# A change to a kernel

A Trainium2 kernel in Tile. Each change is traced through the code before it is run; then its result is given, and at the end why.

## The inputs

From the reference program:

~~~python
D_MODEL = 2048
BATCH = 1
SEQ = 256
DEPTH = 1
DEC_BATCH = 1
DEC_SEQ = 64
PAST_LEN = 512
CHUNK = 64
N_META = 16
META_PAD = (-N_META) % CHUNK
CONV_K = 4
EPS = 1e-6
SSD_D_INNER = D_MODEL
SSD_HEAD_DIM = 64
SSD_HEADS = SSD_D_INNER // SSD_HEAD_DIM
SSD_GROUPS = 4
SSD_HPG = SSD_HEADS // SSD_GROUPS
SSD_STATE = 128
SSD_CONV_CH = SSD_D_INNER + 2 * SSD_GROUPS * SSD_STATE
GDN_HEADS = 16
GDN_HEAD_DIM = D_MODEL // GDN_HEADS
GDN_WIDTH = GDN_HEADS * GDN_HEAD_DIM
GDN_CONV_CH = 3 * GDN_WIDTH
MIX_WIDTH = SSD_D_INNER + GDN_WIDTH
D_FF = 4 * D_MODEL
SPLITS = (SSD_D_INNER, SSD_CONV_CH, SSD_HEADS, GDN_CONV_CH, GDN_WIDTH, GDN_HEADS, GDN_HEADS, D_MODEL, D_MODEL)
IN_COLS = sum(SPLITS)
SPLIT_IDX = tuple(int(v) for v in np.cumsum(SPLITS)[:-1])
kernel_name = "hybrid_ssd_gdn_streaming_step"
_first_inputs = setup_inputs
_narrow_inputs = setup_inputs
~~~

The reference program's inputs, by name, type and shape:

~~~text
x_prompt: float32 [1, 256, 2048]
x_sample: float32 [1, 64, 2048]
state_ssd_conv: float32 [1, 1, 3, 3072]
state_ssd: float32 [1, 1, 32, 64, 128]
state_gdn_conv: float32 [1, 1, 3, 6144]
state_gdn: float32 [1, 1, 16, 128, 128]
meta_tokens: float32 [16, 2048]
norm_mix_w: float32 [1, 2048]
w_in: float32 [1, 2048, 17472]
ssd_conv_w: float32 [1, 4, 3072]
ssd_conv_b: float32 [1, 3072]
ssd_dt_bias: float32 [1, 32]
ssd_a_log: float32 [1, 32]
ssd_d: float32 [1, 32]
ssd_norm_w: float32 [1, 2048]
gdn_conv_w: float32 [1, 4, 6144]
gdn_dt_bias: float32 [1, 16]
gdn_a_log: float32 [1, 16]
gdn_norm_w: float32 [1, 128]
w_out: float32 [1, 4096, 2048]
norm_mlp_w: float32 [1, 2048]
w_up: float32 [1, 2048, 8192]
w_down: float32 [1, 8192, 2048]
norm_f_w: float32 [2048]
~~~

## The kernel

This version passes the check below. Parts that the changes do not touch are left out, as marked.

~~~python
from contextlib import ExitStack
import concourse.bass as bass
import concourse.tile as tile
from concourse import mybir
from concourse.masks import make_identity
from concourse._compat import with_exitstack
F32 = mybir.dt.float32
F32R = mybir.dt.float32r
AF = mybir.ActivationFunctionType
ALU = mybir.AluOpType
AX = mybir.AxisListType
P = 128
D = 2048
KD = D // P
NMETA = 16
NPR = 256
NSA = 64
NLATE = NMETA - 4
NT = NMETA + NPR + NSA
NO = NPR + NSA
DFF = 4 * D
EPS = 1e-6
NEG = -1e30
BS = 32
C_ZA, C_X, C_B, C_C, C_DT = 0, 2048, 4096, 4608, 5120
C_Q, C_K, C_V, C_ZB = 5152, 7200, 9248, 11296
C_BETA, C_A, C_GA, C_GB = 13344, 13360, 13376, 15424
CH_LO = (0, 80, 208)
CH_N = (80, 128, 128)
L_LO = (16, 80, 208)
L_N = (64, 128, 128)
X_N = (96, 128, 128)
O_LO = (0, 64, 192)
@with_exitstack
def tile_hybrid_step(ctx: ExitStack, tc: tile.TileContext, i: dict, o: dict):
    nc = tc.nc
    PSUM = bass.MemoryType.PSUM
    const = ctx.enter_context(tc.tile_pool(name="const", bufs=1))
    keep = ctx.enter_context(tc.tile_pool(name="keep", bufs=1))
    wpool = ctx.enter_context(tc.tile_pool(name="wpool", bufs=2))
    dpool = ctx.enter_context(tc.tile_pool(name="dpool", bufs=1, space=bass.MemoryType.DRAM))
    psb = ctx.enter_context(tc.tile_pool(name="psb", bufs=4, space=PSUM))
    pss = ctx.enter_context(tc.tile_pool(name="pss", bufs=4, space=PSUM))
    def scr(name):
        return pss.tile([P, 512], F32, tag="sc", name=name)
    def mm(out, lhsT, rhs, start=True, stop=True, **kw):
        nc.tensor.matmul(out, lhsT=lhsT, rhs=rhs, start=start, stop=stop, **kw)
    def act(out, in_, func=AF.Copy, **kw):
        nc.scalar.activation(out=out, in_=in_, func=func, **kw)
    def tt(eng, out, a, b, op):
        eng.tensor_tensor(out=out, in0=a, in1=b, op=op)
    def stt(out, a, s, b, op0, op1):
        nc.vector.scalar_tensor_tensor(out=out, in0=a, scalar=s, in1=b, op0=op0, op1=op1)
    V, G = nc.vector, nc.gpsimd
    MUL, ADD, SUB = ALU.mult, ALU.add, ALU.subtract
    ctx.enter_context(tc.manual_schedule(engines={mybir.EngineType.PE}))
    ident = const.tile([P, P], F32, name="ident")
    make_identity(nc, ident)
    ones = const.tile([P, P], F32, name="ones")
    G.memset(ones, 1.0)
    half_pow = const.tile([P, 4], F32, name="half_pow")
    G.memset(half_pow, 0.5)
    nhalf_pow = const.tile([P, 4], F32, name="nhalf_pow")
    G.memset(nhalf_pow, -0.5)
    def transp(out, in_):
        n = in_.shape[0]
        nc.tensor.transpose(out, in_, ident[:n, :n])
    tri = const.tile([P, P], F32, name="tri")
    trib = const.tile([P, P], F32, name="trib")
    def masks():
        G.affine_select(out=tri, in_=ones, pattern=[[1, P]], compare_op=ALU.is_ge, fill=0.0, base=0, channel_multiplier=-1)
        G.tensor_copy(trib, tri)
        G.memset(trib[:64, 64:], 0.0)
    def new_u(name):
        return (keep.tile([P, KD, NT], F32R, tag="uh", name=name + "h"),
                keep.tile([P, KD, NT], F32R, tag="ul", name=name + "l"))
    uh, ul = new_u("u")
    acc = keep.tile([P, KD, NO], F32, name="acc")
    par = const.tile([P, 73], F32, name="par")
    cwa = const.tile([P, 4, 24], F32, name="cwa")
    cwb = const.tile([P, 4, 48], F32, name="cwb")
    sta = const.tile([P, 3, 24], F32, name="sta")
    stb = const.tile([P, 3, 48], F32, name="stb")
    dvec = const.tile([P, 16], F32, name="dvec")
    cso = const.tile([P, 6, 72], F32, name="cso")
    acs = const.tile([P, 3, 48], F32, name="acs")
    wdec = const.tile([P, 3, 48], F32, name="wdec")
    wd = const.tile([P, 3, 32], F32, name="wd")
    dt = const.tile([P, 3, 32], F32, name="dt")
    beta = const.tile([P, 3, 16], F32, name="beta")
    neg_eg = const.tile([P, 3, 16], F32, name="neg_eg")
    etot = const.tile([P, 3, 48], F32, name="etot")
    NM, SN, NP_, CB_, GN = 0, 16, 32, 48, 72
    rowd = dpool.tile([2, 48, NT], F32, name="rowd")
    xTd = dpool.tile([KD, P, NO], F32, name="xTd")
    hAd = dpool.tile([KD, P, NO], F32, name="hAd")
    DG = P * P + P
    aD = [dpool.tile([3, 4, DG], F32, name=f"aD{n}") for n in range(2)]
    uD = [dpool.tile([3, 4, DG], F32, name=f"uD{n}") for n in range(2)]
    uTD = [dpool.tile([3, 4, P // BS, BS, BS], F32, name=f"uTD{n}") for n in range(2)]
    def whole(t, c, n=P):
        return t[c, :, :P * P].rearrange("h (s t) -> s h t", t=P)[:n, :, :n]
    def diag(t):
        r = t.rearrange("c h (b r) -> (c h b) r", r=BS * P + BS)
        return r[:, :BS * P].rearrange("q (s t) -> q s t", t=P)[:, :, :BS]
    win, wout, wup, wdn = i["w_in"][0], i["w_out"][0], i["w_up"][0], i["w_down"][0]
    NQ = 4
    stream, raws, split = [], {}, {}
    def plan(srcs, nk):
        for c in range(nk // 4):
            stream.append([(c0, w[c * 512:(c + 1) * 512, :]) for c0, w in srcs])
    def plan_proj(c0):
        plan([(0, win[:, c0:c0 + 256])], KD)
    def plan_out(r0):
        for b in range(8):
            plan([(0, wout[r0:r0 + 512, b * 256:(b + 1) * 256])], 4)
    def plan_ssd(g):
        for b in range(2):
            plan_proj(C_X + g * 512 + b * 256)
        plan([(0, win[:, C_B + g * P:C_B + (g + 1) * P]), (P, win[:, C_C + g * P:C_C + (g + 1) * P])], KD)
        for b in range(2):
            plan_proj(C_ZA + g * 512 + b * 256)
    def plan_gdn(g):
        for c0 in (C_K, C_Q, C_V, C_ZB):
            for b in range(2):
                plan_proj(c0 + g * 512 + b * 256)
    plan_ssd(0)
    plan_ssd(1)
# ... lines 129 to 146 left out
    for q in range(NQ):
        for b in range(8):
            plan([(0, wup[:, q * 2048 + b * 256:q * 2048 + (b + 1) * 256])], KD)
        for b in range(8):
            plan([(0, wdn[q * 2048:(q + 1) * 2048, b * 256:(b + 1) * 256])], 16)
    def wload(n):
        if n >= len(stream) or n in raws:
            return
        raw = wpool.tile([P, 4, 256], F32, tag="raw", name="raw", bufs=3)
        for c0, src in stream[n]:
            nc.sync.dma_start(raw[:, :, c0:c0 + src.shape[1]], src.rearrange("(k p) c -> p k c", p=P))
        raws[n] = raw
    def wsplit(n):
        if n >= len(stream) or n in split:
            return
        wload(n)
        hi = wpool.tile([P, 4, 256], F32R, tag="hi", name="hi", bufs=3)
        act(hi, raws[n])
        lo = wpool.tile([P, 4, 256], F32R, tag="lo", name="lo", bufs=3)
        tt(G if n == 3 else V, lo, raws[n], hi.bitcast(F32), SUB)
        split[n] = hi, lo
    used, hold = [0], [len(stream)]
    def block(nk, mov, n0s, n1):
        pt = [psb.tile([P, 512], F32, tag="big", name="pbig") for _ in range(2)]
        nch = nk // 4
        for c in range(nch):
            n = used[0]
            used[0] += 1
            wload(n + 3)
            for m in range(n, n + 3):
                if m < hold[0]:
                    wsplit(m)
            hi, lo = split[n]
            order = [(j, k) for k in range(4) for j in range(2)] if n < KD // 4 else [(j, k) for j in range(2) for k in range(4)]
            for j, k in order:
                n0, w = n0s[j], slice(j * P, (j + 1) * P)
                ps = pt[j][:, :n1 - n0]
                xh, xl = mov(c * 4 + k)
                first, last = c == 0 and k == 0, c == nch - 1 and k == 3
                mm(ps, hi[:, k, w], xh[:, n0:n1], first, False)
                rest = ((hi, xl), (lo, xh))[::-1 if n < KD // 4 else 1]
                for m, (a, x) in enumerate(rest):
                    mm(ps, a[:, k, w], x[:, n0:n1], False, last and m == 1)
                if not (last and j):
                    yield 3 * (n1 - n0 + 5) / 2400.0
        return pt
    def run(main, side=None):
        t = 0.0
        for w in main:
            t -= w
            while side is not None and t <= 0.0:
                d = next(side, None)
                if d is None:
                    side = None
                else:
                    t = max(t, -0.5) + d
        for _ in side or ():
            pass
    def umov(k):
        return uh[:, k, :], ul[:, k, :]
    def proj(n0=0, n1=None):
        return (yield from block(KD, umov, (n0, n0 if n1 is None else n1), NT))
    front = ctx.enter_context(ExitStack())
    start = ExitStack()
    fpool = front.enter_context(tc.tile_pool(name="fpool", bufs=1))
    NPRE, NC_, LAG = 2, 4, 8
    pre = [fpool.tile([P, 6 + NT], F32, name=f"pre{n}") for n in range(NPRE)]
# ... lines 214 to 216 left out
    cpool = front.enter_context(tc.tile_pool(name="cpool", bufs=1))
    sp0 = start.enter_context(tc.tile_pool(name="sp0", bufs=1))
    blk = sp0.tile([P, P], F32, name="blk")
    halfm = sp0.tile([P, 2, P], F32, name="halfm")
    tok = sp0.tile([P, 3, 64], F32, name="tok")
    zero = sp0.tile([P, 4 * DG // P], F32, name="zero")
# ... lines 223 to 229 left out
    for t in (tok, zero, acs):
        G.memset(t, 0.0)
    xctx = ExitStack()
    xp = xctx.enter_context(tc.tile_pool(name="xp", bufs=1))
    xs = []
    segs = [[(0, "meta", 0, 16), (16, "pr", 0, 96)], [(0, "pr", 96, 112)], [(0, "pr", 208, 48), (48, "sa", 0, 64)]]
    src = {"meta": i["meta_tokens"], "pr": i["x_prompt"][0], "sa": i["x_sample"][0]}
    def load_x(n):
        for p0, s, r0, nr in segs[n]:
            nc.sync.dma_start(xs[n][p0:p0 + nr, :], src[s][r0:r0 + nr, :])
    for n in range(3):
        xs.append(xp.tile([112, D], F32, name=f"x{n}"))
    load_x(0)
    load_x(1)
    prow = sp0.tile([73, P], F32, name="prow")
    for r0, name, nr in ((NM, "norm_mix_w", 16), (SN, "ssd_norm_w", 16), (NP_, "norm_mlp_w", 16), (CB_, "ssd_conv_b", 24), (GN, "gdn_norm_w", 1)):
        nc.sync.dma_start(prow[r0:r0 + nr, :], i[name][0].rearrange("(t c) -> t c", c=P))
    load_x(2)
    warm = sp0.tile([P, 1], F32, name="warm")
    act(warm, ones[:, 0:1], AF.Square)
    def load_cols(dst, row, n):
        ps = scr("pcol")
        transp(ps[:, :n], row[:n, :])
        V.tensor_copy(dst, ps[:, :n])
    xT = [cpool.tile([P, 4, NT], F32, tag=t, name="xT", bufs=b) for t, b in (("q", 2), ("k", 2), ("v", 1))]
    xT.append(sp0.tile([P, 4, NT], F32, name="xT3"))
    junk = acc.rearrange("p k n -> p (k n)")[:112, :]
    ssx = sp0.tile([112, 4], F32, name="ssx")
    rsx = sp0.tile([112, 3], F32, name="rsx")
    dgx = sp0.tile([112, 3, 112], F32, name="dgx")
    rbx = sp0.tile([P, NT], F32, name="rbx")
    HD = D // 2
    def sumsq(f, x, d0, n):
        d = junk[:, d0:d0 + x.shape[1]]
        if f is act:
            act(d, x, AF.Square, accum_out=ssx[:, n:n + 1])
        else:
            V.scalar_tensor_tensor(out=d, in0=x, scalar=1.0, in1=x, op0=MUL, op1=MUL, accum_out=ssx[:, n:n + 1])
    def flip(n, k):
        ps = scr("pu").rearrange("p (k t) -> p k t", k=4)[:, :, :112]
        for m in range(4):
            transp(ps[:, m, :], xs[n][:, (k + m) * P:(k + m + 1) * P])
        return xT[k // 4][:, :, n * 112:(n + 1) * 112], ps
    def root(n):
        r = rsx[:, n:n + 1]
        V.tensor_scalar(out=r, in0=ssx[:, n:n + 1], scalar1=1.0 / D, scalar2=EPS, op0=MUL, op1=ADD)
        tt(G, r, r, nhalf_pow[:112, 0:1], ALU.pow)
    def spread_d(n):
        V.tensor_scalar(out=dgx[:, n, :], in0=ident[:112, :112], scalar1=rsx[:, n:n + 1], scalar2=None, op0=MUL)
    manual = ExitStack()
    manual.enter_context(tc.manual_schedule())
    pw_ = scr("pwarm")
    for n in range(8):
        mm(pw_[:, :P], ident, ident)
    prx = psb.tile([P, 512], F32, tag="big", name="prx")
    sumsq(act, xs[0], 0, 0)
    for k in range(0, KD, 4):
        (V.tensor_copy if k < 8 else act)(*flip(0, k))
    root(0)
    sumsq(V, xs[1], D, 1)
    for k in range(0, KD, 4):
        act(*flip(1, k))
    root(1)
    load_cols(par, prow, 73)
    for n in range(3):
        wload(n)
    sumsq(act, xs[2][:, :HD], 0, 2)
    sumsq(V, xs[2][:, HD:], D, 3)
    tt(V, ssx[:, 2:3], ssx[:, 2:3], ssx[:, 3:4], ADD)
    root(2)
    spread_d(0)
    spread_d(1)
    act(*flip(2, 0))
    late = [flip(2, k) for k in (4, 8, 12)]
    spread_d(2)
    wsplit(0)
    for n in range(3):
        mm(prx[:, n * 112:(n + 1) * 112], ones[:112, :], dgx[:, n, :])
    act(rbx, prx[:, :NT])
    for a in late:
        act(*a)
    xctx.close()
    sp = start.enter_context(tc.tile_pool(name="sp", bufs=1))
    ut = {}
    def u_scale(k):
        ut[k] = sp0.tile([P, NT], F32, tag="ut", name="ut", bufs=6)
        tt(G if k % 2 else V, ut[k], xT[k // 4][:, k % 4, :], rbx, MUL)
    def u_split(k):
        t, w = ut.pop(k), par[:, NM + k:NM + k + 1]
        act(uh[:, k, :], t, AF.Copy, scale=w)
        stt(ul[:, k, :], t, w, uh[:, k, :].bitcast(F32), MUL, SUB)
    def ctile(tag, name, bufs):
        return cpool.tile([P, 4, NT], F32, tag=tag, name=name, bufs=bufs)
    def ftile(name):
        return fpool.tile([P, 340], F32, tag="c", name=name, bufs=NC_)[:, :NO]
    def conv(ps, ti, w, ct, bias, st, dst, n0=0):
        t = pre[npre[0] % NPRE]
        npre[0] += 1
        act(t[:, 3 + n0:275], ps[:, 0:272 - n0])
        act(t[:, 278:342], ps[:, 272 - n0:336 - n0])
        G.tensor_copy(t[:, 275:278], st)
        G.tensor_copy(cso[:, 0:3, ti], t[:, 272:275])
        G.tensor_copy(cso[:, 3:6, ti], t[:, 339:342])
        c = fpool.tile([P, 340], F32, tag="c", name="c", bufs=NC_)
        if bias is None:
            act(c[:, n0:339], t[:, n0:339], AF.Copy, scale=w[:, 0, ct:ct + 1])
        else:
            act(c[:, n0:339], t[:, n0:339], AF.Identity, scale=w[:, 0, ct:ct + 1], bias=bias)
        for k in range(1, 4):
            stt(c[:, n0:339], t[:, n0 + k:k + 339], w[:, k, ct:ct + 1], c[:, n0:339], MUL, ADD)
        m0 = NMETA if n0 else 0
        act(dst[:, m0:272], c[:, m0:272], AF.Silu)
        act(dst[:, 272:336], c[:, 275:339], AF.Silu)
    def conv_a(ps, ct, dst, n0=0):
        conv(ps, ct, cwa, ct, par[:, CB_ + ct:CB_ + ct + 1], sta[:, :, ct], dst, n0)
    def conv_b(ps, ct, dst, n0=0):
        conv(ps, 24 + ct, cwb, ct, None, stb[:, :, ct], dst, n0)
    def proj_ssd(g):
        x4 = ctile("q", "x4", 2)
        bc = ctile("k", "bc", 2)
        z4 = cpool.tile([P, 4, NO], F32, tag="z", name="z4", bufs=1)
        for b in range(2):
            pt = yield from proj()
            for j in range(2):
                conv_a(pt[j], g * 4 + b * 2 + j, x4[:, b * 2 + j, :])
        pt = yield from proj(0, NLATE)
        conv_a(pt[0], 16 + g, bc[:, 0, :])
        conv_a(pt[1], 20 + g, bc[:, 1, :], NLATE)
        for b in range(2):
            pt = yield from proj(NMETA)
            for j in range(2):
                act(z4[:, b * 2 + j, :], pt[j][:, :NO], AF.Silu)
        return x4, bc, z4
    def proj_gdn(g):
        ts = [ctile("q", "q4", 2), ctile("k", "k4", 2), ctile("v", "v4", 1)]
        z4 = cpool.tile([P, 4, NO], F32, tag="z", name="z4", bufs=1)
        for n in (1, 0, 2):
            for b in range(2):
                n0 = NLATE if n == 0 else 0
                pt = yield from proj(n0)
                for j in range(2):
                    conv_b(pt[j], n * 16 + g * 4 + b * 2 + j, ts[n][:, b * 2 + j, :], n0)
        for b in range(2):
            pt = yield from proj(NMETA)
            for j in range(2):
                act(z4[:, b * 2 + j, :], pt[j][:, :NO], AF.Silu)
        return (*ts, z4)
    main0, tiles0 = None, []
    def kept(gen, to):
        to.append((yield from gen))
    main0 = kept(proj_ssd(0), tiles0)
    hold[0] = 0
    for k in range(4):
        u_scale(k)
    for k in range(KD):
        u_split(k)
        if k + 4 < KD:
            u_scale(k + 4)
        if k % 4 == 1 and k < KD - 4:
            wsplit(k // 4 + 1)
        for _ in range(2 if k < KD - 1 else 1):
            next(main0)
    manual.close()
    hold[0] = len(stream)
    cra = sp.tile([96, P], F32, name="cra")
    nc.sync.dma_start(cra, i["ssd_conv_w"][0].rearrange("k (t c) -> (k t) c", c=P))
    crb = [sp.tile([96, P], F32, name=f"crb{n}") for n in range(2)]
    crb_src = i["gdn_conv_w"][0].rearrange("k (t c) -> (k t) c", c=P)
    for n in range(2):
        nc.sync.dma_start(crb[n], crb_src[n * 96:(n + 1) * 96, :])
    sra = sp.tile([72, P], F32, name="sra")
    nc.sync.dma_start(sra, i["state_ssd_conv"][0, 0].rearrange("k (t c) -> (k t) c", c=P))
    srb = [sp.tile([72, P], F32, name=f"srb{n}") for n in range(2)]
    srb_src = i["state_gdn_conv"][0, 0].rearrange("k (t c) -> (k t) c", c=P)
    for n in range(2):
        nc.sync.dma_start(srb[n], srb_src[n * 72:(n + 1) * 72, :])
    for h in range(2):
        nc.sync.dma_start(dvec[h * 64:(h + 1) * 64, :], i["ssd_d"][0].rearrange("(t h) -> h t", h=2)[h].partition_broadcast(64))
    pb = sp.tile([P, 2, 48], F32, name="pb")
# ... lines 409 to 412 left out
    load_cols(cwa.rearrange("p k t -> p (k t)"), cra, 96)
    load_cols(sta.rearrange("p k t -> p (k t)"), sra, 72)
    for n in range(2):
        load_cols(cwb.rearrange("p k t -> p (k t)")[:, n * 96:(n + 1) * 96], crb[n], 96)
        load_cols(stb.rearrange("p k t -> p (k t)")[:, n * 72:(n + 1) * 72], srb[n], 72)
    wt = sp.tile([P, KD, 64], F32, name="wt")
    nc.sync.dma_start(wt[:, :, 0:32], win[:, C_DT:C_DT + 32].rearrange("(k p) c -> p k c", p=P))
    nc.sync.dma_start(wt[:, :, 32:64], win[:, C_BETA:C_BETA + 32].rearrange("(k p) c -> p k c", p=P))
    ptok = psb.tile([P, 512], F32, tag="big", name="ptok")
    for n in range(2):
        w, wr = wt[:, n * 8:(n + 1) * 8, :], wpool.tile([P, 8, P], F32R, tag="hi", name="wtr", bufs=3)
        act(wr[:, :, 0:64], w)
        tt(V, wr[:, :, 64:], w, wr[:, :, 0:64].bitcast(F32), SUB)
        for k in range(8):
            mm(ptok[:, :NT], wr[:, k, :], uh[:, n * 8 + k, :], n == 0 and k == 0, False)
            mm(ptok[:, :NT], wr[:, k, :], ul[:, n * 8 + k, :], False, n == 1 and k == 7)
    tokT = sp.tile([P, NT], F32, name="tokT")
    act(tokT, ptok[:, :NT])
    def tokens():
        yield 1.0
        for c in range(3):
            lo, n = CH_LO[c], CH_N[c]
            ps = scr("ptk")
            transp(ps[:n, :P], tokT[:, lo:lo + n])
            V.tensor_copy(tok[:n, c, :], ps[:n, :64])
            tt(V, tok[:n, c, :], tok[:n, c, :], ps[:n, 64:P], ADD)
        nega = sp.tile([P, 48], F32, name="nega")
        act(nega, pb[:, 1, :], AF.Exp)
        V.tensor_scalar(out=nega, in0=nega, scalar1=-1.0, scalar2=None, op0=MUL)
        sx = sp.tile([P, 3, 48], F32, name="sx")
        for a, b, t0 in ((0, 32, 0), (32, 48, 48)):
            tt(V, sx[:, :, a:b], tok[:, :, t0:t0 + b - a], pb[:, 0:1, a:b].to_broadcast([P, 3, b - a]), ADD)
        e = sp.tile([P, 3, 48], F32, name="e")
        s_ = sp.tile([P, 3, 48], F32, name="s_")
        s2 = sp.tile([P, 3, 48], F32, name="s2")
        pl = sp.tile([P, 3, 48], F32, name="pl")
        stt(e, sx, -1.0, sx, MUL, ALU.max)
        act(e, e, AF.Exp, scale=-1.0)
        V.tensor_scalar(out=s_, in0=e, scalar1=2.0, scalar2=None, op0=ADD)
        V.reciprocal(s_, s_)
        tt(V, s_, s_, e, MUL)
        tt(V, s2, s_, s_, MUL)
        V.tensor_scalar(out=pl, in0=s2, scalar1=1.0 / 17, scalar2=None, op0=MUL)
        for d in (15, 13, 11, 9, 7, 5, 3):
            stt(pl, pl, 1.0 / d, s2, ADD, MUL)
        stt(pl, pl, 1.0, s_, ADD, MUL)
        V.tensor_scalar(out=pl, in0=pl, scalar1=2.0, scalar2=None, op0=MUL)
        stt(pl, sx, 0.0, pl, ALU.max, ADD)
        V.tensor_copy(dt, pl[:, :, 0:32])
        la = sp.tile([P, 3, 48], F32, name="la")
        tt(V, la, pl, nega.unsqueeze(1).to_broadcast([P, 3, 48]), MUL)
        act(beta, tok[:, :, 32:48], AF.Exp, scale=-1.0)
        V.tensor_scalar(out=beta, in0=beta, scalar1=1.0, scalar2=None, op0=ADD)
        V.reciprocal(beta, beta)
        yield 15.5
        pcum = scr("pcum")
        ptot = scr("ptot")
        pv = pcum[:, :144].rearrange("p (c h) -> p c h", h=48)
        tv = ptot[:, :288].rearrange("p (c h) -> p c h", h=48)
        mm(pv[:80, 0, :], tri[:80, :80], la[:80, 0, :])
        mm(pv[:, 1, :], tri, la[:, 1, :])
        mm(pv[:, 2, :], trib, la[:, 2, :])
        mm(tv[:, 0, :], ones[:80, :], la[:80, 0, :])
        mm(tv[:, 1, :], ones, la[:, 1, :])
        mm(tv[:, 2, :], blk, la[:, 2, :])
        mm(tv[:, 3, :], halfm[:, 0, :], la[:, 2, :])
        mm(tv[:, 4, :], halfm[:, 1, :], la[:, 2, :])
        V.tensor_copy(acs[:80, 0, :], pv[:80, 0, :])
        V.tensor_copy(acs[:, 1:3, :], pv[:, 1:3, :])
        tt(V, wdec, tv[:, 0:3, :], acs, SUB)
        act(wdec, wdec, AF.Exp)
        act(etot[:, 0, :], tv[:, 1, :], AF.Exp)
        act(etot[:, 1:3, :], tv[:, 3:5, :], AF.Exp)
        act(neg_eg, acs[:, :, 32:48], AF.Exp)
        V.tensor_scalar(out=neg_eg, in0=neg_eg, scalar1=-1.0, scalar2=None, op0=MUL)
        tt(V, wd, dt, wdec[:, :, 0:32], MUL)
        yield 2.5
        rows = sp.tile([48, 2, NT], F32, name="rows")
# ... lines 491 to 498 left out
    def new_y():
        return (cpool.tile([P, 4, NO], F32R, tag="yh", name="yh"), cpool.tile([P, 4, NO], F32R, tag="yl", name="yl"))
    def rstd_bcast(pool, ssum, n, width):
        pc = scr("prs")
        mm(pc[:n, 256:257], ssum[:, :n], ones[:, 0:1])
        r = pool.tile([P, 1], F32, tag="r1", name="r1", bufs=2)
        V.tensor_scalar(out=r[:n], in0=pc[:n, 256:257], scalar1=1.0 / width, scalar2=EPS, op0=MUL, op1=ADD)
        tt(G, r[:n], r[:n], nhalf_pow[:n, 0:1], ALU.pow)
        dg = pool.tile([P, P], F32, tag="dg", name="dg", bufs=2)
        V.tensor_scalar(out=dg[:n, :n], in0=ident[:n, :n], scalar1=r[:n, 0:1], scalar2=None, op0=MUL)
        yield 4.2
        pr = scr("prb")
        mm(pr[:, :n], ones[:n, :], dg[:n, :n])
        return pr[:, :n]
    def scan_ssd(g, sg, x4, bc, z4):
        gh = slice(g * 8, (g + 1) * 8)
        eab = sg.tile([P, 4, NT], F32, tag="eab", name="eab")
# ... lines 516 to 518 left out
        def load_decay(c):
            em = sg.tile([P, 8, P], F32, tag="E", name="em", bufs=2)
            nc.sync.dma_start(em[:CH_N[c], :, :L_N[c]], rowd[0, gh, L_LO[c]:L_LO[c] + L_N[c]].partition_broadcast(CH_N[c]))
            ems.append(em)
        hs = sg.tile([P, 512], F32, tag="h", name="hs", bufs=4)
        sti = sg.tile([P, 4, P], F32, tag="sio", name="sio", bufs=2)
# ... lines 525 to 527 left out
        ps = scr("psi")
# ... lines 529 to 532 left out
        def by_head(t, n, per_head):
            return t[:n].rearrange("s (h p) -> s h p", p=64), per_head.unsqueeze(2).to_broadcast([n, 8, 64])
        for c in range(3):
# ... lines 536 to 542 left out
            bt = [sg.tile([P, P], F32R, tag=f"bt{m}", name="bt", bufs=2) for m in range(2)]
# ... lines 544 to 548 left out
            xt = sg.tile([P, 512], F32, tag="xt", name="xt", bufs=1)
            xw = sg.tile([P, 512], F32, tag="xw", name="xw", bufs=1)
            psv, wdv = by_head(ps, n, wd[:n, c, gh])
            tt(V, xw[:n].rearrange("s (h p) -> s h p", p=64), psv, wdv, MUL)
            xwr = [sg.tile([P, 512], F32R, tag=f"xw{m}", name="xwr", bufs=1) for m in range(2)]
            act(xwr[0][:n], xw[:n])
            tt(V, xwr[1][:n], xw[:n], xwr[0][:n].bitcast(F32), SUB)
            yz = sg.tile([P, 4, P], F32, tag="yz", name="yz", bufs=2)
            tt(G, yz[:, :, :nl], x4[:, :, l0:l0 + nl], dvec[:, g * 4:(g + 1) * 4].unsqueeze(2).to_broadcast([P, 4, nl]), MUL)
            cb = sg.tile([P, P], F32, tag="cb", name="cb", bufs=2)
# ... lines 559 to 573 left out
            for ph, (e, h, r0, r1) in zip(phs, upd):
                hn = sg.tile([P, 512], F32, tag="h", name="hn", bufs=4)
# ... lines 576 to 599 left out
            if c:
                yo = sg.tile([P, 4, P], F32, tag="yo", name="yo", bufs=1)
# ... lines 602 to 608 left out
            sq = sg.tile([P, 4, P], F32, tag="sq", name="sq", bufs=1)
# ... lines 610 to 622 left out
            if c == 2:
                for h, dst in zip(new, (o["ssd_p"], o["ssd_s"])):
# ... lines 625 to 627 left out
                    st = sg.tile([P, 4, P], F32, tag="sio", name="sio", bufs=2)
# ... lines 629 to 631 left out
    def scan_gdn(g, sg, q4, k4, v4, z4):
# ... lines 633 to 635 left out
        def t2k(tag, name, bufs):
            return sg.tile([P, 4, P], F32, tag=tag, name=name, bufs=bufs)
# ... lines 638 to 640 left out
        def pview(name):
            return scr(name).rearrange("p (h c) -> p h c", h=4)
        def small(tag, bufs=2):
            return sg.tile([P, 4], F32, tag=tag, name=tag, bufs=bufs)
        def ssq(src, n, dst):
            q = t2k("sq", "sq", 2)
            for h in heads:
                act(q[:n, h, :], src[:, h, :], AF.Square, accum_out=dst[:n, h:h + 1])
        def b4(t, n, w=P):
            return t[:n].unsqueeze(2).to_broadcast([n, 4, w])
        em, a, kw, kk, cf, qq = [], [], [], [], [], []
        eq = []
        for h in heads:
            e_ = fpool.tile([P, 340], F32, tag="c", name="eq", bufs=NC_)
# ... lines 655 to 707 left out
        NB = 12 * (P // BS)
        nb, HB = NB // 3, BS // 2
        NE = 64 + NB
        ab = sg.tile([P, BS, BS], F32, tag="TZ", name="ab", bufs=1)
# ... lines 712 to 725 left out
        ub = sg.tile([P, BS, BS], F32, tag="XW", name="ub", bufs=1)
        def rows(s0):
            for e in range(2):
                act(ub[:NB, s0:s0 + HB, e * HB:(e + 1) * HB].rearrange("p s t -> p t s"), ubt[e * 64:e * 64 + NB, :, s0:s0 + HB])
# ... lines 730 to 739 left out
        u = sg.tile([P, 3, 4, P], F32, tag="U", name="u")
# ... lines 741 to 746 left out
        tr = sg.tile([P, 12, 64], F32, tag="TZ", name="tr", bufs=1)
# ... lines 748 to 755 left out
            def view(t):
                return t.rearrange("p (c h t) -> p c h t", h=4, t=r)
# ... lines 758 to 781 left out
        for c in range(3):
# ... lines 783 to 787 left out
            xw = sg.tile([P, 8, P], F32, tag="XW", name="xw", bufs=1)
# ... lines 789 to 825 left out
            def update(pS, e, s):
                for h in heads:
                    stt(s[:, h, :], s[:, h, :], etot[:, e, 32 + g * 4 + h:33 + g * 4 + h], pS[:, h, :], MUL, ADD)
# ... lines 829 to 852 left out
            tt(V, yl[:, :, o0:o0 + nl], ob[:, :, :nl], yh[:, :, o0:o0 + nl].bitcast(F32), SUB)
    def out_proj(r0, y, first, merge=None):
        yh, yl = y
        for b in range(8):
            pt = yield from block(4, lambda k: (yh[:, k, :], yl[:, k, :]), (0, 0), NO)
            for j in range(2):
                d, pj = acc[:, b * 2 + j, :], pt[j][:, :NO]
                if merge:
                    merge(b * 2 + j, pj)
                elif first:
                    act(d, pj)
                else:
                    tt(V, d, d, pj, ADD)
    def scratch():
        for k in range(KD):
            nc.sync.dma_start(xTd[k], xT[k // 4][:, k % 4, NMETA:])
            yield 1.0
        for n in range(2):
            for t in (aD, uD):
                for c in range(3):
                    nc.sync.dma_start(t[n][c].rearrange("h (p r) -> (h p) r", r=4 * DG // P), zero)
    def chain(*gens):
        for g in gens:
            yield from g
    def gate_a():
        done = []
        def store():
            nc.sync.dma_start(hAd[done[0][0]], done.pop(0)[1])
        for b in range(8):
            pt = yield from proj(NMETA)
            for j in range(2):
                k = b * 2 + j
                xr = ftile("xr")
                nc.sync.dma_start(xr, xTd[k])
                sgt = ftile("sgt")
                act(sgt, pt[j][:, :NO], AF.Sigmoid)
                tt(V, sgt, sgt, acc[:, k, :], MUL)
                tt(G, sgt, sgt, xr, ADD)
                done.append((k, sgt))
                if len(done) > 1:
                    store()
        store()
    sgb = []
    def gate_b():
        for b in range(8):
            if b % 2 == 0:
                sgb.append(cpool.tile([P, 4, NO], F32, tag="qksv"[b // 2], name="sgb", bufs=[2, 2, 1, 1][b // 2]))
            pt = yield from proj(NMETA)
            for j in range(2):
                k = b * 2 + j
                s, d = sgb[-1][:, k % 4, :], acc[:, k, :]
                act(s, pt[j][:, :NO], AF.Sigmoid)
                xr = ftile("xr")
                nc.sync.dma_start(xr, hAd[k])
                tt(V, d, d, s, MUL)
                tt(G, d, d, xr, ADD)
    run(main0, chain(tokens(), scratch()))
    start.close()
    ys, tiles = {}, [tiles0[0]]
    def out_a(g):
        yield from out_proj(g * 512, ys[g], g == 0)
    def out_b(g):
        yield from out_proj(2048 + g * 512, ys[4 + g], g == 0)
    with ExitStack() as sctx:
        sg = sctx.enter_context(tc.tile_pool(name="sg", bufs=1))
        run(kept(proj_ssd(1), tiles), scan_ssd(0, sg, *tiles[0]))
        run(chain(out_a(0), kept(proj_ssd(2), tiles)), scan_ssd(1, sg, *tiles[1]))
        run(chain(out_a(1), kept(proj_ssd(3), tiles)), scan_ssd(2, sg, *tiles[2]))
        run(chain(out_a(2), kept(proj_gdn(0), tiles)), scan_ssd(3, sg, *tiles[3]))
    with ExitStack() as sctx:
        sg = sctx.enter_context(tc.tile_pool(name="sgg", bufs=1))
        run(chain(out_a(3), gate_a(), kept(proj_gdn(1), tiles)), scan_gdn(0, sg, *tiles[4]))
        run(chain(out_b(0), kept(proj_gdn(2), tiles)), scan_gdn(1, sg, *tiles[5]))
        run(chain(out_b(1), kept(proj_gdn(3), tiles)), scan_gdn(2, sg, *tiles[6]))
        run(chain(out_b(2), gate_b()), scan_gdn(3, sg, *tiles[7]))
        hnh, hnl = new_u("hn")
        h2 = const.tile([P, NO], F32, name="h2")
        def normed(k):
            d, w = acc[:, k, :], par[:, NP_ + k:NP_ + k + 1]
            act(hnh[:, k, :NO], d, AF.Copy, scale=w)
            stt(hnl[:, k, :NO], d, w, hnh[:, k, :NO].bitcast(F32), MUL, SUB)
        def merge(k, pt):
            d, q = acc[:, k, :], ftile("q")
            tt(V, q, sgb[k // 4][:, k % 4, :], pt, MUL)
            tt(V, d, d, q, ADD)
            if k >= LAG:
                normed(k - LAG)
        run(out_proj(3584, ys[7], False, merge))
        for k in range(KD - LAG, KD):
            normed(k)
    front.close()
    mp = ctx.enter_context(tc.tile_pool(name="mp", bufs=1))
    rbc = mp.tile([P, NO], F32, name="rbc")
    def mlp_rstd():
        toks = ((0, 0), (128, 0), (192, 64))
        yield 5.0
        for k in range(KD):
            q = h2 if k == 0 else mp.tile([P, NO], F32, tag="hf", name="q", bufs=3)
            act(q, acc[:, k, :], AF.Square)
            if k:
                tt(V, h2, h2, q, ADD)
            yield 0.9
        pc = scr("prs")
        r = mp.tile([P, 4], F32, name="rm")
        G.memset(r, 1.0)
        for n, (t0, _) in enumerate(toks):
            mm(pc[:, n:n + 1], h2[:, t0:t0 + P], ones[:, 0:1])
        V.tensor_scalar(out=r[:, 0:3], in0=pc[:, 0:3], scalar1=1.0 / D, scalar2=EPS, op0=MUL, op1=ADD)
        tt(G, r, r, nhalf_pow, ALU.pow)
        pr = scr("prb")
        yield 3.5
        for n, (t0, d) in enumerate(toks):
            dg = mp.tile([P, P], F32, tag="dg", name="dg", bufs=3)
# ... lines 966 to 968 left out
    def conv_states():
        for r in range(6):
            yield 1.0
            ps = scr("pcs")
            transp(ps[:72, :P], cso[:, r, :])
            ct = mp.tile([72, P], F32, tag="ct", name="ct", bufs=2)
            act(ct, ps[:72, :P])
            a, b = (o["ssd_conv_p"], o["gdn_conv_p"]) if r < 3 else (o["ssd_conv_s"], o["gdn_conv_s"])
            nc.sync.dma_start(a[0, 0, r % 3].rearrange("(t c) -> t c", c=P), ct[:24, :])
            nc.sync.dma_start(b[0, 0, r % 3].rearrange("(t c) -> t c", c=P), ct[24:, :])
    hid = {}
    def hidden(q, b, pt):
        hh, hl = hid[q]
        for j in range(2):
            k = b * 2 + j
            t = mp.tile([P, NO], F32, tag="hf", name="hf", bufs=3)
            stt(t, pt[j][:, :NO], 0.0, rbc, ALU.max, MUL)
            act(t, t, AF.Square)
            act(hh[:, k, :], t)
            tt(V, hl[:, k, :], t, hh[:, k, :].bitcast(F32), SUB)
    def mlp_up():
        return (yield from block(KD, lambda k: (hnh[:, k, :], hnl[:, k, :]), (0, 0), NO))
    def mlp_down(q, b):
        hh, hl = hid[q]
        pt = yield from block(16, lambda k: (hh[:, k, :], hl[:, k, :]), (0, 0), NO)
        for j in range(2):
            d = acc[:, b * 2 + j, :]
            tt(V, d, d, pt[j][:, :NO], ADD)
    def mlp_first():
        return [(yield from mlp_up()), (yield from mlp_up())]
    toks = ((0, slice(0, P), 0), (P, slice(0, P), P), (192, slice(64, P), 256))
    fss = mp.tile([P, 3, 8], F32, name="fss")
    fsum = mp.tile([P, 3], F32, name="fsum")
    frs = mp.tile([P, 3], F32, name="frs")
    yts = []
    def final_tiles():
        for name in ("uh", "ul"):
            t = keep.tile([P, KD, NT], F32R, tag=name, name="yt").bitcast(F32).rearrange("p k n -> p (k n)")
            yts.extend((t[:, 0:D], t[:, D:2 * D]))
        nc.sync.dma_start(yts[3], i["norm_f_w"].partition_broadcast(P))
    def final_part(b, t):
        w, (t0, n, _) = slice(b * 256, (b + 1) * 256), toks[t]
        ps = scr("pf")
        for k in range(2):
            transp(ps[:, k * P:(k + 1) * P], acc[:, b * 2 + k, t0:t0 + P])
        fj = mp.tile([P, 256], F32, tag="fj", name="fj", bufs=2)
        act(fj[n], ps[n, :256], AF.Square, accum_out=fss[n, t, b:b + 1])
        tt(V, yts[t][n, w], ps[n, :256], yts[3][n, w], MUL)
    def final_cols(b):
        for t in range(3):
            yield 1.5
            final_part(b, t)
    def final_sum():
        for t, (_, n, _) in enumerate(toks):
            r = fsum[n, t:t + 1]
            V.tensor_reduce(out=r, in_=fss[n, t, 0:7], axis=AX.X, op=ADD)
            V.tensor_scalar(out=r, in0=r, scalar1=1.0 / D, scalar2=EPS, op0=MUL, op1=ADD)
        yield 1.0
    for q in range(NQ):
        hid[q] = (mp.tile([P, 16, NO], F32R, tag="hh", name="hh"), mp.tile([P, 16, NO], F32R, tag="hl", name="hl"))
# ... lines 1029 to 1041 left out
    H = D // 2
# ... lines 1043 to 1058 left out
_INS = ["x_prompt", "x_sample", "state_ssd_conv", "state_ssd", "state_gdn_conv", "state_gdn", "meta_tokens", "norm_mix_w",
        "w_in", "ssd_conv_w", "ssd_conv_b", "ssd_dt_bias", "ssd_a_log", "ssd_d", "ssd_norm_w", "gdn_conv_w", "gdn_dt_bias",
        "gdn_a_log", "gdn_norm_w", "w_out", "norm_mlp_w", "w_up", "w_down", "norm_f_w"]
_OUTS = [("y_prompt", (1, 256, 2048)), ("y_sample", (1, 64, 2048)),
         ("ssd_conv_p", (1, 1, 3, 3072)), ("ssd_p", (1, 1, 32, 64, 128)), ("gdn_conv_p", (1, 1, 3, 6144)), ("gdn_p", (1, 1, 16, 128, 128)),
         ("ssd_conv_s", (1, 1, 3, 3072)), ("ssd_s", (1, 1, 32, 64, 128)), ("gdn_conv_s", (1, 1, 3, 6144)), ("gdn_s", (1, 1, 16, 128, 128))]
def kernel(**inputs):
# ... lines 1066 to 1072 left out
    for name in _INS:
        a = _np.ascontiguousarray(inputs[name])
        arrays[f"in_{name}_dram"] = a
        ins[name] = nc.dram_tensor(f"in_{name}_dram", a.shape, _mybir.dt.from_np(a.dtype), kind="ExternalInput").ap()
    for name, shape in _OUTS:
        outs[name] = nc.dram_tensor(f"out_{name}_dram", shape, _mybir.dt.float32, kind="ExternalOutput").ap()
# ... lines 1079 to 1083 left out
~~~

## The check

Each version is built for the chip and then run in the instruction-level simulator with its race detector on. The run must end, and the outputs must be finite and agree with the reference within bounds. A version can fail by a data race, a semaphore race, a deadlock, NaN or inf, wrong values, a read of memory that it has not written, or a refusal by the build. The simulator fills memory that was never written with NaN and refuses most reads of bytes that still belong to an earlier tile. Tile gives a tile its slot at its first write; tiles of one tag take their slots in the order in which the code first writes them, while other ready work may be reordered; a deadlock over slots is found when the kernel is built.

## Change 1, to the kernel above

~~~diff
--- before.py
+++ after.py
@@ -161,10 +161,17 @@
             return
         wload(n)
         hi = wpool.tile([P, 4, 256], F32R, tag="hi", name="hi", bufs=3)
-        act(hi, raws[n])
         lo = wpool.tile([P, 4, 256], F32R, tag="lo", name="lo", bufs=3)
-        tt(G if n == 3 else V, lo, raws[n], hi.bitcast(F32), SUB)
+        if n < NRAW:
+            for k in range(4):
+                w = par[:, NM + n % 4 * 4 + k:NM + n % 4 * 4 + k + 1]
+                act(hi[:, k, :], raws[n][:, k, :], AF.Copy, scale=w)
+                stt(lo[:, k, :], raws[n][:, k, :], w, hi[:, k, :].bitcast(F32), MUL, SUB)
+        else:
+            act(hi, raws[n])
+            tt(V, lo, raws[n], hi.bitcast(F32), SUB)
         split[n] = hi, lo
+    NRAW = 2 * KD // 4
     used, hold = [0], [len(stream)]
     def block(nk, mov, n0s, n1):
         pt = [psb.tile([P, 512], F32, tag="big", name="pbig") for _ in range(2)]
@@ -231,102 +238,99 @@
         G.memset(t, 0.0)
     xctx = ExitStack()
     xp = xctx.enter_context(tc.tile_pool(name="xp", bufs=1))
-    xs = []
-    segs = [[(0, "meta", 0, 16), (16, "pr", 0, 96)], [(0, "pr", 96, 112)], [(0, "pr", 208, 48), (48, "sa", 0, 64)]]
+    X_LO, XS = (0, P, 2 * P), (P, P, NT - 2 * P)
+    segs = [[(0, "meta", 0, 16), (16, "pr", 0, 112)], [(0, "pr", 112, 128)], [(0, "pr", 240, 16), (16, "sa", 0, 64)]]
     src = {"meta": i["meta_tokens"], "pr": i["x_prompt"][0], "sa": i["x_sample"][0]}
-    def load_x(n):
+    xs = [xp.tile([P, D], F32, name=f"x{n}") for n in range(3)]
+    HD = D // 2
+    def load_x(n, c0=0, c1=D):
         for p0, s, r0, nr in segs[n]:
-            nc.sync.dma_start(xs[n][p0:p0 + nr, :], src[s][r0:r0 + nr, :])
-    for n in range(3):
-        xs.append(xp.tile([112, D], F32, name=f"x{n}"))
+            nc.sync.dma_start(xs[n][p0:p0 + nr, c0:c1], src[s][r0:r0 + nr, c0:c1])
+    manual = ExitStack()
+    manual.enter_context(tc.manual_schedule())
+    warm = sp0.tile([P, 1], F32, name="warm")
+    act(warm, ones[:, 0:1], AF.Square)
+    prow = sp0.tile([73, P], F32, name="prow")
+    for r0, name, nr in ((NM, "norm_mix_w", 16), (SN, "ssd_norm_w", 16), (NP_, "norm_mlp_w", 16), (CB_, "ssd_conv_b", 24), (GN, "gdn_norm_w", 1)):
+        nc.scalar.dma_start(prow[r0:r0 + nr, :], i[name][0].rearrange("(t c) -> t c", c=P))
+    turned = []
+    for dst, source, n in ((cwa, i["ssd_conv_w"][0], 96), (sta, i["state_ssd_conv"][0, 0], 72), (cwb, i["gdn_conv_w"][0], 96), (stb, i["state_gdn_conv"][0, 0], 72)):
+        flat = source.rearrange("k (t c) -> (k t) c", c=P)
+        cols = dst.rearrange("p k t -> p (k t)")
+        for r0 in range(0, flat.shape[0], n):
+            row = sp0.tile([96, P], F32, name=f"row{len(turned)}")
+            nc.scalar.dma_start(row[:n, :], flat[r0:r0 + n, :])
+            turned.append((cols[:, r0:r0 + n], row, n))
     load_x(0)
     load_x(1)
-    prow = sp0.tile([73, P], F32, name="prow")
-    for r0, name, nr in ((NM, "norm_mix_w", 16), (SN, "ssd_norm_w", 16), (NP_, "norm_mlp_w", 16), (CB_, "ssd_conv_b", 24), (GN, "gdn_norm_w", 1)):
-        nc.sync.dma_start(prow[r0:r0 + nr, :], i[name][0].rearrange("(t c) -> t c", c=P))
-    load_x(2)
-    warm = sp0.tile([P, 1], F32, name="warm")
-    act(warm, ones[:, 0:1], AF.Square)
+    wload(0)
+    load_x(2, 0, HD)
+    load_x(2, HD, D)
+    wload(1)
+    wload(2)
     def load_cols(dst, row, n):
         ps = scr("pcol")
         transp(ps[:, :n], row[:n, :])
         V.tensor_copy(dst, ps[:, :n])
+    def warmer(n):
+        ps = scr("pwarm")
+        for _ in range(n):
+            mm(ps[:, :P], ident, ident)
     xT = [cpool.tile([P, 4, NT], F32, tag=t, name="xT", bufs=b) for t, b in (("q", 2), ("k", 2), ("v", 1))]
     xT.append(sp0.tile([P, 4, NT], F32, name="xT3"))
-    junk = acc.rearrange("p k n -> p (k n)")[:112, :]
-    ssx = sp0.tile([112, 4], F32, name="ssx")
-    rsx = sp0.tile([112, 3], F32, name="rsx")
-    dgx = sp0.tile([112, 3, 112], F32, name="dgx")
+    flat = acc.rearrange("p k n -> p (k n)")
+    ssx = sp0.tile([P, 3], F32, name="ssx")
+    rsx = sp0.tile([P, 3], F32, name="rsx")
+    dgx = sp0.tile([P, 3, P], F32, name="dgx")
     rbx = sp0.tile([P, NT], F32, name="rbx")
-    HD = D // 2
-    def sumsq(f, x, d0, n):
-        d = junk[:, d0:d0 + x.shape[1]]
+    def flip(n, k):
+        x0, w = X_LO[n], XS[n]
+        ps = scr("pu").rearrange("p (k t) -> p k t", k=4)[:, :, :w]
+        for m in range(4):
+            transp(ps[:, m, :], xs[n][:w, (k + m) * P:(k + m + 1) * P])
+        h, l = uh[:, k:k + 4, x0:x0 + w], ul[:, k:k + 4, x0:x0 + w]
+        act(h, ps)
+        tt(V, l, ps, h.bitcast(F32), SUB)
+    def sumsq(f, n):
+        x, d, s = xs[n][:XS[n], :], flat[:XS[n], n % 2 * D:(n % 2 + 1) * D], ssx[:XS[n], n:n + 1]
         if f is act:
-            act(d, x, AF.Square, accum_out=ssx[:, n:n + 1])
+            act(d, x, AF.Square, accum_out=s)
         else:
-            V.scalar_tensor_tensor(out=d, in0=x, scalar=1.0, in1=x, op0=MUL, op1=MUL, accum_out=ssx[:, n:n + 1])
-    def flip(n, k):
-        ps = scr("pu").rearrange("p (k t) -> p k t", k=4)[:, :, :112]
-        for m in range(4):
-            transp(ps[:, m, :], xs[n][:, (k + m) * P:(k + m + 1) * P])
-        return xT[k // 4][:, :, n * 112:(n + 1) * 112], ps
+            V.scalar_tensor_tensor(out=d, in0=x, scalar=1.0, in1=x, op0=MUL, op1=MUL, accum_out=s)
     def root(n):
-        r = rsx[:, n:n + 1]
-        V.tensor_scalar(out=r, in0=ssx[:, n:n + 1], scalar1=1.0 / D, scalar2=EPS, op0=MUL, op1=ADD)
-        tt(G, r, r, nhalf_pow[:112, 0:1], ALU.pow)
-    def spread_d(n):
-        V.tensor_scalar(out=dgx[:, n, :], in0=ident[:112, :112], scalar1=rsx[:, n:n + 1], scalar2=None, op0=MUL)
-    manual = ExitStack()
-    manual.enter_context(tc.manual_schedule())
-    pw_ = scr("pwarm")
-    for n in range(8):
-        mm(pw_[:, :P], ident, ident)
-    prx = psb.tile([P, 512], F32, tag="big", name="prx")
-    sumsq(act, xs[0], 0, 0)
-    for k in range(0, KD, 4):
-        (V.tensor_copy if k < 8 else act)(*flip(0, k))
-    root(0)
-    sumsq(V, xs[1], D, 1)
-    for k in range(0, KD, 4):
-        act(*flip(1, k))
-    root(1)
-    load_cols(par, prow, 73)
-    for n in range(3):
-        wload(n)
-    sumsq(act, xs[2][:, :HD], 0, 2)
-    sumsq(V, xs[2][:, HD:], D, 3)
-    tt(V, ssx[:, 2:3], ssx[:, 2:3], ssx[:, 3:4], ADD)
-    root(2)
-    spread_d(0)
-    spread_d(1)
-    act(*flip(2, 0))
-    late = [flip(2, k) for k in (4, 8, 12)]
-    spread_d(2)
-    wsplit(0)
-    for n in range(3):
-        mm(prx[:, n * 112:(n + 1) * 112], ones[:112, :], dgx[:, n, :])
-    act(rbx, prx[:, :NT])
-    for a in late:
-        act(*a)
-    xctx.close()
-    sp = start.enter_context(tc.tile_pool(name="sp", bufs=1))
-    ut = {}
-    def u_scale(k):
-        ut[k] = sp0.tile([P, NT], F32, tag="ut", name="ut", bufs=6)
-        tt(G if k % 2 else V, ut[k], xT[k // 4][:, k % 4, :], rbx, MUL)
-    def u_split(k):
-        t, w = ut.pop(k), par[:, NM + k:NM + k + 1]
-        act(uh[:, k, :], t, AF.Copy, scale=w)
-        stt(ul[:, k, :], t, w, uh[:, k, :].bitcast(F32), MUL, SUB)
+        r = rsx[:XS[n], n:n + 1]
+        V.tensor_scalar(out=r, in0=ssx[:XS[n], n:n + 1], scalar1=1.0 / D, scalar2=EPS, op0=MUL, op1=ADD)
+        tt(G, r, r, nhalf_pow[:XS[n], 0:1], ALU.pow)
+        V.tensor_scalar(out=dgx[:XS[n], n, :XS[n]], in0=ident[:XS[n], :XS[n]], scalar1=r, scalar2=None, op0=MUL)
+    def spread():
+        prx = scr("prx")
+        for n in range(3):
+            mm(prx[:, X_LO[n]:X_LO[n] + XS[n]], ones[:XS[n], :], dgx[:XS[n], n, :XS[n]])
+        act(rbx, prx[:, :NT])
+    un = [flat[:, k * NT:(k + 1) * NT] for k in range(KD - 1)] + [sp0.tile([P, NT], F32, name="un")]
+    def whole_x(q):
+        tt(G, xT[q], uh[:, q * 4:q * 4 + 4, :].bitcast(F32), ul[:, q * 4:q * 4 + 4, :].bitcast(F32), ADD)
+    def renorm():
+        yield 4.9
+        for k in range(KD):
+            w = par[:, NM + k:NM + k + 1]
+            tt(V if k % 4 == 3 else G, un[k], xT[k // 4][:, k % 4, :], rbx, MUL)
+            act(uh[:, k, :], un[k], AF.Copy, scale=w)
+            stt(ul[:, k, :], un[k], w, uh[:, k, :].bitcast(F32), MUL, SUB)
+            yield 1.0
     def ctile(tag, name, bufs):
         return cpool.tile([P, 4, NT], F32, tag=tag, name=name, bufs=bufs)
     def ftile(name):
         return fpool.tile([P, 340], F32, tag="c", name=name, bufs=NC_)[:, :NO]
-    def conv(ps, ti, w, ct, bias, st, dst, n0=0):
+    def conv(ps, ti, w, ct, bias, st, dst, n0=0, rb=None):
         t = pre[npre[0] % NPRE]
         npre[0] += 1
-        act(t[:, 3 + n0:275], ps[:, 0:272 - n0])
-        act(t[:, 278:342], ps[:, 272 - n0:336 - n0])
+        if rb is None:
+            act(t[:, 3 + n0:275], ps[:, 0:272 - n0])
+            act(t[:, 278:342], ps[:, 272 - n0:336 - n0])
+        else:
+            tt(V, t[:, 3:275], ps[:, 0:272], rb[:, 0:272], MUL)
+            tt(V, t[:, 278:342], ps[:, 272:336], rb[:, 272:336], MUL)
         G.tensor_copy(t[:, 275:278], st)
         G.tensor_copy(cso[:, 0:3, ti], t[:, 272:275])
         G.tensor_copy(cso[:, 3:6, ti], t[:, 339:342])
@@ -340,8 +344,8 @@
         m0 = NMETA if n0 else 0
         act(dst[:, m0:272], c[:, m0:272], AF.Silu)
         act(dst[:, 272:336], c[:, 275:339], AF.Silu)
-    def conv_a(ps, ct, dst, n0=0):
-        conv(ps, ct, cwa, ct, par[:, CB_ + ct:CB_ + ct + 1], sta[:, :, ct], dst, n0)
+    def conv_a(ps, ct, dst, n0=0, rb=None):
+        conv(ps, ct, cwa, ct, par[:, CB_ + ct:CB_ + ct + 1], sta[:, :, ct], dst, n0, rb)
     def conv_b(ps, ct, dst, n0=0):
         conv(ps, 24 + ct, cwb, ct, None, stb[:, :, ct], dst, n0)
     def proj_ssd(g):
@@ -351,7 +355,7 @@
         for b in range(2):
             pt = yield from proj()
             for j in range(2):
-                conv_a(pt[j], g * 4 + b * 2 + j, x4[:, b * 2 + j, :])
+                conv_a(pt[j], g * 4 + b * 2 + j, x4[:, b * 2 + j, :], 0, None if g else rbx)
         pt = yield from proj(0, NLATE)
         conv_a(pt[0], 16 + g, bc[:, 0, :])
         conv_a(pt[1], 20 + g, bc[:, 1, :], NLATE)
@@ -379,30 +383,51 @@
         to.append((yield from gen))
     main0 = kept(proj_ssd(0), tiles0)
     hold[0] = 0
-    for k in range(4):
-        u_scale(k)
+    warmer(6)
+    load_cols(par, prow, 73)
+    for t in turned[:2]:
+        load_cols(*t)
+    for k in range(0, KD, 4):
+        flip(0, k)
+    for t in turned[2:]:
+        load_cols(*t)
+    warmer(3)
+    for k in range(0, KD, 4):
+        flip(1, k)
+    wsplit(0)
+    warmer(3)
+    flip(2, 0)
+    flip(2, 4)
     for k in range(KD):
-        u_split(k)
-        if k + 4 < KD:
-            u_scale(k + 4)
-        if k % 4 == 1 and k < KD - 4:
-            wsplit(k // 4 + 1)
         for _ in range(2 if k < KD - 1 else 1):
             next(main0)
+        if k == 0:
+            wsplit(1)
+        elif k == 1:
+            flip(2, 8)
+        elif k == 2:
+            flip(2, 12)
+            sumsq(act, 0)
+        elif k == 3:
+            sumsq(V, 1)
+            for q in range(4):
+                whole_x(q)
+            root(0)
+        elif k == 4:
+            wsplit(2)
+            sumsq(act, 2)
+        elif k == 7:
+            root(1)
+            wsplit(3)
+        elif k == 9:
+            root(2)
+        elif k == 12:
+            spread()
+            wsplit(4)
     manual.close()
     hold[0] = len(stream)
-    cra = sp.tile([96, P], F32, name="cra")
-    nc.sync.dma_start(cra, i["ssd_conv_w"][0].rearrange("k (t c) -> (k t) c", c=P))
-    crb = [sp.tile([96, P], F32, name=f"crb{n}") for n in range(2)]
-    crb_src = i["gdn_conv_w"][0].rearrange("k (t c) -> (k t) c", c=P)
-    for n in range(2):
-        nc.sync.dma_start(crb[n], crb_src[n * 96:(n + 1) * 96, :])
-    sra = sp.tile([72, P], F32, name="sra")
-    nc.sync.dma_start(sra, i["state_ssd_conv"][0, 0].rearrange("k (t c) -> (k t) c", c=P))
-    srb = [sp.tile([72, P], F32, name=f"srb{n}") for n in range(2)]
-    srb_src = i["state_gdn_conv"][0, 0].rearrange("k (t c) -> (k t) c", c=P)
-    for n in range(2):
-        nc.sync.dma_start(srb[n], srb_src[n * 72:(n + 1) * 72, :])
+    xctx.close()
+    sp = start.enter_context(tc.tile_pool(name="sp", bufs=1))
     for h in range(2):
         nc.sync.dma_start(dvec[h * 64:(h + 1) * 64, :], i["ssd_d"][0].rearrange("(t h) -> h t", h=2)[h].partition_broadcast(64))
     pb = sp.tile([P, 2, 48], F32, name="pb")
@@ -410,26 +435,22 @@
     nc.sync.dma_start(pb[:, 0, 32:48], i["gdn_dt_bias"][0].partition_broadcast(P))
     nc.sync.dma_start(pb[:, 1, 0:32], i["ssd_a_log"][0].partition_broadcast(P))
     nc.sync.dma_start(pb[:, 1, 32:48], i["gdn_a_log"][0].partition_broadcast(P))
-    load_cols(cwa.rearrange("p k t -> p (k t)"), cra, 96)
-    load_cols(sta.rearrange("p k t -> p (k t)"), sra, 72)
-    for n in range(2):
-        load_cols(cwb.rearrange("p k t -> p (k t)")[:, n * 96:(n + 1) * 96], crb[n], 96)
-        load_cols(stb.rearrange("p k t -> p (k t)")[:, n * 72:(n + 1) * 72], srb[n], 72)
     wt = sp.tile([P, KD, 64], F32, name="wt")
     nc.sync.dma_start(wt[:, :, 0:32], win[:, C_DT:C_DT + 32].rearrange("(k p) c -> p k c", p=P))
     nc.sync.dma_start(wt[:, :, 32:64], win[:, C_BETA:C_BETA + 32].rearrange("(k p) c -> p k c", p=P))
-    ptok = psb.tile([P, 512], F32, tag="big", name="ptok")
-    for n in range(2):
-        w, wr = wt[:, n * 8:(n + 1) * 8, :], wpool.tile([P, 8, P], F32R, tag="hi", name="wtr", bufs=3)
-        act(wr[:, :, 0:64], w)
-        tt(V, wr[:, :, 64:], w, wr[:, :, 0:64].bitcast(F32), SUB)
-        for k in range(8):
-            mm(ptok[:, :NT], wr[:, k, :], uh[:, n * 8 + k, :], n == 0 and k == 0, False)
-            mm(ptok[:, :NT], wr[:, k, :], ul[:, n * 8 + k, :], False, n == 1 and k == 7)
-    tokT = sp.tile([P, NT], F32, name="tokT")
-    act(tokT, ptok[:, :NT])
     def tokens():
-        yield 1.0
+        yield 8.0
+        ptok = scr("ptok")
+        for n in range(2):
+            w, wr = wt[:, n * 8:(n + 1) * 8, :], wpool.tile([P, 8, P], F32R, tag="hi", name="wtr", bufs=3)
+            act(wr[:, :, 0:64], w)
+            tt(V, wr[:, :, 64:], w, wr[:, :, 0:64].bitcast(F32), SUB)
+            for k in range(8):
+                mm(ptok[:, :NT], wr[:, k, :], uh[:, n * 8 + k, :], n == 0 and k == 0, False)
+                mm(ptok[:, :NT], wr[:, k, :], ul[:, n * 8 + k, :], False, n == 1 and k == 7)
+        tokT = sp.tile([P, NT], F32, name="tokT")
+        act(tokT, ptok[:, :NT])
+        yield 2.0
         for c in range(3):
             lo, n = CH_LO[c], CH_N[c]
             ps = scr("ptk")
@@ -906,7 +927,7 @@
                 nc.sync.dma_start(xr, hAd[k])
                 tt(V, d, d, s, MUL)
                 tt(G, d, d, xr, ADD)
-    run(main0, chain(tokens(), scratch()))
+    run(main0, chain(renorm(), tokens(), scratch()))
     start.close()
     ys, tiles = {}, [tiles0[0]]
     def out_a(g):
~~~

### Trace

1. Hunks in order.
 - `wsplit`: for n < `NRAW` = 2*16//4 = 8, `hi`/`lo` are made per k from `raws[n]` times a `par` column; otherwise as before. Tags `hi`, `lo`, `raw`, bufs=3 each.
 - Setup: `xs` become [128, D], split 128/128/80. Parameter rows load on the ACT queue, x and weights on SP. `flip` writes `uh`/`ul` raw. `sumsq`, `root`, `spread` feed `rbx`; `prx` moves to tag `sc`. `un` views lie on `acc`; `whole_x` and `renorm` are new.
 - `conv`/`conv_a`: new `rb` multiply, used for g == 0 x blocks.
 - Manual loop: new order of flips, splits and statistics.
 - `xctx.close()` and `sp` move later; conv row loads leave `sp`.
 - `tokens`: the `wtr` tiles (tag `hi`) and the `ptok` matmuls move inside the generator, after `yield 8.0`; `ptok` takes tag `sc`.
 - `run` now gets `chain(renorm(), tokens(), scratch())`.

2. Folded weights. `plan_ssd(0)` puts x block b=0 at stream 0..3 and b=1 at 4..7, so 8 entries are scaled. The column is `NM + n % 4 * 4 + k`: n=0 gives 0..3, n=5 gives 4..7, n=7 gives 12..15, matching `mov(c * 4 + k)`. `load_cols(par, prow, 73)` is issued before `wsplit(0)`. The algebra (x·w)W times r agrees with `tt(V, t[:, 3:275], ps[:, 0:272], rb[:, 0:272], MUL)`. Each such operation has one PSUM input, which the Trainium skill's page on PSUM allows.

3. Shapes. Rows: 16+112 = 128; 128; 16+64 = 80; sum 336 = NT. `flip` uses four slices of at most 128 columns, 512 fp32, one bank. `turned` has 1+1+2+2 = 6 entries; each reads `row[:n, :]`, exactly the rows its DMA wrote. `un`: 15*336 = 5040 of the 5120 elements of `acc`, the sixteenth being its own tile. `sumsq` ends at 4096. The three `prx` matmuls write disjoint columns, one each; a later `first_mm` clears bits, not data. No fault here.

4. Space. `sp0` loses `ut` (6*1344 = 8064 B) and gains six rows (3072), `un` (1344) and 192 for `dgx`; `sp` loses six rows. Growth is negative, so nothing is refused for space.

5. Manual loop. `block` 0 has 32 groups and 31 yields; 15*2+1 = 31 `next` calls reach group 31. Chunk 1 starts in trip k=4, and `wsplit(1)` came at k=0. Chunk 2 starts at k=8, after `wsplit(2)` at k=4. Chunk 3 starts at k=12, after `wsplit(3)` at k=7. Slots: `hi` 3 needs `hi` 0 released, whose last reader is group 8 (trip 3), before k=7. `hi` 4 needs `hi` 1, last read at group 16 (trip 7), before k=12. `wload(5)` at group 17 needs raw 2, read by `wsplit(2)`. `flip(2, 8)` and `flip(2, 12)` precede chunks 2 and 3. `whole_x` follows every flip. The loop is sound.

6. Does `renorm` overwrite raw `uh` before block 1 has read it? In `run`, the first main yield comes after group 32 of block 0, both convs and group B1 of block 1. A full-width group costs 3*341/2400 = 0.42625. The value of t stays above -0.42625, so the clamp at -0.5 never acts, and the side resumes when total main time W reaches the sum of its yields. k=0 is renormalized at W ≥ 4.9, which is B12; chunk 0 was read by B8. k=4 comes at W ≥ 8.9, B21; its last read is B13. k=8 comes at 12.9, B31; its last read is B21. k=12 comes at 16.9, in block 2, after B32. All raw reads come first.

7. The opposite direction: block 2 (B and C columns, stream 8..11, unscaled) must read normalized values. k=15 is renormalized at W ≥ 19.9. Block 1 ends with W = 31*0.42625 = 13.21375; the remaining 6.69 is about 16 groups of block 2, while k=12..15 are first read from group 25. Closed by the same count; `tokens` also starts only after `renorm` ends.

8. Tag `hi` in `tokens`. `wr` is `wpool.tile([P, 8, P], F32R, tag="hi", name="wtr", bufs=3)`, so it takes one of three slots. At every chunk start `block` runs `for m in range(n, n + 3)` with `wsplit(m)`, so `hi` n, n+1 and n+2 occupy all three slots until the last group of chunk n has read `hi` n. Where in a chunk does the side issue the `ptok` matmuls?

9. Count. `renorm` yields 4.9 + 16 = 20.9, then `tokens` yields 8.0, so the code resumes at W ≥ 28.9. Block 2 uses `proj(0, NLATE)`: j=0 groups cost 0.42625, j=1 groups 3*(324+5)/2400 = 0.41125. One chunk is 3.35, four are 13.4, less the final group that does not yield: 12.98875. After block 2, W = 26.2025. Block 3 is `proj(NMETA)`, 3*325/2400 = 0.40625 per group. After its group 6, W = 28.64; after group 7, W = 29.046. The side resumes after group 7 of chunk n=12.

10. State there: `wsplit` 12, 13 and 14 have been issued, and `hi` 14 took the slot of `hi` 11. Group 8 of chunk 12 (j=1, k=3) still has to read `hi` 12 and is not yet issued. The code now issues `act(wr[:, :, 0:64], w)`, the first write of `wtr` 0, then `mm(ptok[:, :NT], wr[:, k, :], ...)`. PE is under `tc.manual_schedule(engines={mybir.EngineType.PE})`, so its instructions keep code order: `ptok` matmuls first, then group 8. `wtr` 0 waits for a `hi` slot; the earliest release is `hi` 12, which needs group 8; group 8 is behind the `ptok` matmuls on PE, which need `wtr` 0. `hi` 13 and `hi` 14 are read later still. That is a cycle.

11. Could another order break it? Moving the ACT or V work does not help, since no slot is free without group 8, and PE may not be reordered. The old code issued `ptok` before `run`, when only split 3 was still being read and `hold` had kept splits 4 and 5 unissued, so two slots could be had. The change lost that condition. Had the resume fallen after group 8, `hi` 12 would have been released; group 7 does not give that.

12. The left-out lines of `tokens` follow the `ptok` part and do not touch this point. `scratch` still reads `xT` before `start.close()`, and the g=0 `rbx` reads also come before it.

13. Weighing: values, shapes and read order trace clean. The slot cycle on tag `hi` holds on every schedule that respects PE order, and the build should meet it before any simulation. The expected first failure is a deadlock over slots, between `wtr` and the last group of chunk 12.

Verdict before the run: it deadlocks (chance of passing: 6 in 100).

### Result

The version deadlocked.

~~~text
DeadlockException: Deadlock detected!
Tile wtr_927 (needed by I-928, InstActivation from kernel.py::49) is waiting for a slot of tag 'hi' of pool 'wpool' (bufs=3); all of that tag's slots are held by hi_815, hi_845, hi_901.
Tile raw_1075 (needed by I-1076, InstDMACopy from kernel.py::157) is waiting for a slot of tag 'raw' (without tag= or offset=, a tile's tag is its name) of pool 'wpool' (bufs=3); all of that tag's slots are held by raw_1045, raw_899, raw_970.
If the tiles on a line above must be live at the same time, raise bufs= for their tag or give some of them another tag.
  line 1100, in kernel: with _tile.TileContext(nc) as tc:
~~~

## Trying a fix

Steps 8 to 10 found it: wtr_927 waits for tag 'hi', whose three slots hold hi_815, hi_845 and hi_901, one still owed group 8 behind `ptok` on PE; raw_1075 stalls likewise. A slot outside `hi` frees `wtr` from the resume point.

~~~diff
--- before.py
+++ after.py
@@ -443,5 +443,5 @@
         ptok = scr("ptok")
         for n in range(2):
-            w, wr = wt[:, n * 8:(n + 1) * 8, :], wpool.tile([P, 8, P], F32R, tag="hi", name="wtr", bufs=3)
+            w, wr = wt[:, n * 8:(n + 1) * 8, :], sp.tile([P, 8, P], F32R, tag="wtr", name="wtr", bufs=1)
             act(wr[:, :, 0:64], w)
             tt(V, wr[:, :, 64:], w, wr[:, :, 0:64].bitcast(F32), SUB)
~~~

The first `wtr` now needs no weight slot, and the second waits only for the first one's sixteen matmuls, which stand earlier on PE. One slot costs 4096 bytes in `sp`, against 3072 taken out there and 3456 out of `sp0`, so the total stays below the passing version's. What remains is a fault that the deadlock hid: a value or race that only the simulator shows. Chance of passing: 85 in 100.

The patched version passed the check.

The run bears out that the wait of `wtr` for a slot of the `hi` ring was the fault, and that the rest of the change meets the bounds with no race reported; the patched version was not run on a chip. The patch cures the fault for the check. With `bufs=1` it gives up an overlap: the second `wtr` cannot be filled until the matmuls that read the first are done. No other printed place shows the same slip.

## Why change 1 failed

The deciding rule comes from the code and from Tile's slots: a new tile of a full tag must not be needed, on an engine held to code order, ahead of the last reader of the slot it waits for. Before the change, the `ptok` block stood ahead of `run`, and `hold[0] = 0` during the manual loop had kept splits 4 and 5 unissued, so `hi` slots could be freed.

On a chip. The build stops while the instructions are being ordered, so no program exists and nothing reaches a chip.

The trace in hindsight. Steps 8 to 10 decided it, and they hold: the three-slot ring, the resume after group 7 of chunk 12, and the last reader queued behind `ptok` on PE. The ids in the message agree with that count: after `hi_901`, the `lo` tile, one ACT and the subtract take 902 to 904, seven groups of three matmuls take 905 to 925, then comes `ptok` and then `wtr_927`. That makes it the first `wtr` tile.

The patched version's pass settles, in the simulator, the doubts on folded weights (step 2) and read order (steps 6 and 7). It also settles space (step 4), with 4096 bytes per partition more in `sp` than the failing version. Step 12 spoke of the left-out lines of `tokens`, but the count does not rest on them.

To carry over. When a change moves a tile allocation into a generator interleaved with a loop that keeps all `bufs` slots of the same tag live, compute where the generator resumes and check that the slot's last reader is not queued behind the new tile's consumer on an engine held to code order.
